# A change to a kernel

A Trainium2 kernel in raw Bass for eight cores. Each change is traced through the code before it is run; then its result is given, and at the end why.

## The inputs

From the reference program:

~~~python
D_MODEL = 1024
BATCH = 8
SEQ = 2048
DEPTH = 1
N_HEADS_A = 8
HEAD_DIM_A = 64
V_DIM_A = 2 * HEAD_DIM_A
QK_WIDTH = N_HEADS_A * 2 * HEAD_DIM_A
ATTN_WIDTH = N_HEADS_A * V_DIM_A
Q_BLOCK = 128
N_GROUPS_B = 8
CHUNK = 128
GMLP_WIDTH = 1024
GROUP_DIM_B = GMLP_WIDTH // N_GROUPS_B
N_BUCKETS = 32
MAX_DISTANCE = 128
D_FF = 2816
N_SUBLAYERS = 3
N_BRANCHES = 2
EPS = 1e-6
COL_Q = 0
COL_K = COL_Q + QK_WIDTH
COL_V = COL_K + QK_WIDTH
COL_U = COL_V + ATTN_WIDTH
COL_GV = COL_U + GMLP_WIDTH
COL_GATE = COL_GV + GMLP_WIDTH
IN_COLS = COL_GATE + N_BRANCHES * D_MODEL
kernel_name = "hybrid_diffattn_gmlp_macaron_adaln"
def setup_inputs(seed: int = 0) -> dict:
    key = jax.random.key(seed)
    ks = jax.random.split(key, 32)
    f32 = jnp.float32
    L, D = DEPTH, D_MODEL
    def nrm(k, shape, fan_in):
        return jax.random.normal(k, shape, f32) * (fan_in ** -0.5)
    def gain(k, shape):
        return 1.0 + 0.05 * jax.random.normal(k, shape, f32)
    return {
        "x": jax.random.normal(ks[0], (BATCH, SEQ, D), f32),
        "c": jax.random.normal(ks[1], (BATCH, D), f32),
        "w_ada": nrm(ks[2], (L, D, N_SUBLAYERS * 3 * D), D) * 0.5,
        "b_ada": 0.02 * jax.random.normal(ks[3], (L, N_SUBLAYERS * 3 * D), f32),
        "w_ffn1_gate": nrm(ks[4], (L, D, D_FF), D),
        "w_ffn1_up": nrm(ks[5], (L, D, D_FF), D),
        "w_ffn1_down": nrm(ks[6], (L, D_FF, D), D_FF),
        "w_in": nrm(ks[7], (L, D, IN_COLS), D),
        "q_norm_g": gain(ks[8], (L, HEAD_DIM_A)),
        "k_norm_g": gain(ks[9], (L, HEAD_DIM_A)),
        "lam_q1": 0.1 * jax.random.normal(ks[10], (L, HEAD_DIM_A), f32),
        "lam_k1": 0.1 * jax.random.normal(ks[11], (L, HEAD_DIM_A), f32),
        "lam_q2": 0.1 * jax.random.normal(ks[12], (L, HEAD_DIM_A), f32),
        "lam_k2": 0.1 * jax.random.normal(ks[13], (L, HEAD_DIM_A), f32),
        "subln_g": gain(ks[14], (L, V_DIM_A)),
        "rel_bias_table": 0.5 * jax.random.normal(ks[15], (N_BUCKETS, N_HEADS_A), f32),
        "gmlp_ln_g": gain(ks[16], (L, GMLP_WIDTH)),
        "gmlp_ln_b": 0.02 * jax.random.normal(ks[17], (L, GMLP_WIDTH), f32),
        "w_spatial": nrm(ks[18], (L, N_GROUPS_B, CHUNK, CHUNK), CHUNK),
        "b_spatial": 1.0 + 0.05 * jax.random.normal(ks[19], (L, N_GROUPS_B, CHUNK), f32),
        "w_a_proj": nrm(ks[20], (L, ATTN_WIDTH, D), ATTN_WIDTH),
        "w_b_proj": nrm(ks[21], (L, GMLP_WIDTH, D), GMLP_WIDTH),
        "w_o": nrm(ks[22], (L, D, D), D),
        "w_ffn2_gate": nrm(ks[23], (L, D, D_FF), D),
        "w_ffn2_up": nrm(ks[24], (L, D, D_FF), D),
        "w_ffn2_down": nrm(ks[25], (L, D_FF, D), D_FF),
    }
~~~

## The kernel

This version passes the check below. Parts that the changes do not touch are left out, as marked.

~~~python
import math
import numpy as np
from contextlib import ExitStack
import concourse.bass as bass
import concourse.mybir as mybir
from concourse.bass_utils import run_bass_kernel_spmd
F32 = mybir.dt.float32
BF16 = mybir.dt.bfloat16
U8 = mybir.dt.uint8
AF = mybir.ActivationFunctionType
ALU = mybir.AluOpType
D = 1024
S = 2048
DFF = 2816
NCH = 8
NT = 4
TB = 512
H = 8
EPS = 1e-6
COL_Q, COL_K, COL_V, COL_U, COL_GV, COL_GATE = 0, 1024, 2048, 3072, 4096, 5120
SLOT = 6144
NSLOT = 3
NFG = 11
LAM_INIT = 0.8 - 0.6 * math.exp(-0.3 * 0)
A_BADA = 0
A_GQ = 72
A_GK = 73
A_GSUB = 74
A_LAM = 75
A_ID = A_LAM + 256
A_GSB = A_ID + 128
NA = A_GSB + 128
B_TRI = 0
B_WST = 128
B_LNG = B_WST + 1024
B_LNB = B_LNG + 8
B_BS = B_LNB + 8
NB = B_BS + 1024
def _pk(W, c0, c1):
    n = c1 - c0
    return np.ascontiguousarray(W[:, c0:c1].reshape(8, 128, n).transpose(1, 0, 2).reshape(128, 8 * n))
Q_PLAN = {3: [("u", 0), ("b", 0), ("att", 0), ("att", 2), ("att", 4), ("att", 6), ("a", 2)],
# ... lines 43 to 45 left out
def slice_list():
    order = [("ada", k) for k in range(18)] + [("ffn1", g) for g in range(NFG)]
    order += [(k, i) for k in ("u", "gv") for i in range(2)] + [("b", i) for i in range(4)]
    order += [("att", h) for h in range(H)] + [("a", i) for i in range(4)] + [("wo", i) for i in range(2)]
    return order + [("ffn2", g) for g in range(NFG)]
def slice_size(kind):
    return {"ada": 4096, "ffn1": 6144, "ffn2": 6144, "att": 3072}.get(kind, 4096)
# ... lines 53 to 59 left out
        elif kind in ("ffn1", "ffn2"):
# ... lines 61 to 83 left out
        parts.append(a.astype(np.float32, copy=False))
    return np.ascontiguousarray(np.concatenate(parts, axis=1))
def rel_bucket_np(n):
    n = np.asarray(n)
    max_exact = 16
    nf = np.maximum(n, 1).astype(np.float32)
    large = max_exact + (np.log(nf / np.float32(max_exact)) / np.float32(math.log(128 / max_exact))
                         * np.float32(32 - max_exact)).astype(np.int32)
    large = np.minimum(large, 31)
    return np.where(n < max_exact, n, large)
def build_consts(inp):
    cA = np.zeros((128, NA), np.float32)
    cA[:, A_BADA:A_BADA + 72] = inp["b_ada"][0].reshape(72, 128).T
    cA[:, A_GQ] = np.tile(inp["q_norm_g"][0], 2)
    cA[:, A_GK] = np.tile(inp["k_norm_g"][0], 2)
# ... lines 99 to 118 left out
def slice_offsets():
    offs, o = {}, 0
    for key in slice_list():
        offs[key] = o
        o += slice_size(key[0])
    return offs, o
Q_ORDER = (7, 0, 6, 1, 5, 2, 4, 3)
UNITS = (("q", 3), ("k", 0), ("k", 1), ("k", 2), ("k", 3), ("q", 0), ("q", 2), ("q", 1))
UNIT_RANK = {("q", 3): 1, ("q", 0): 2, ("q", 2): 3, ("q", 1): 4, ("k", 0): 1, ("k", 1): 2, ("k", 2): 3, ("k", 3): 4}
MM_TURNS = (0, 8, 9, 16, 18, 24, 27, 32)
NRM_TURNS = (3, 11, 12, 19, 21, 27, 30, 35)
V_TURNS = (4, 14, 22, 29)
T0 = -20
LAG_T = 6
def attention_steps():
    return [(h, Qb, jp) for h in range(H) for Qb in Q_ORDER for jp in range(Qb + 1)]
def attention_fill():
    fill = {}
    for u in range(8):
        fill.setdefault(T0 + 2 * u, []).append(("mm", 0, u))
        fill.setdefault(T0 + 2 * u + 3, []).append(("nrm", 0, u))
    for u in range(4):
        fill.setdefault(T0 + 1 + 4 * u, []).append(("v", 0, u))
    for h in range(1, H):
        for kind, turns in (("mm", MM_TURNS), ("nrm", NRM_TURNS), ("v", V_TURNS)):
            for u, t in enumerate(turns):
                fill.setdefault(36 * (h - 1) + t, []).append((kind, h, u))
    return fill
def ring_table(order, banks):
    bank, before = {}, {}
    for n, key in enumerate(order):
        bank[key] = banks[n % len(banks)]
        before[key] = order[n - len(banks)] if n >= len(banks) else None
    return bank, before
def ffn1_steps():
    out = [("sq", 0), ("sum", 0), ("rs", 0), ("sq", 1), ("sum", 1), ("rs", 1)]
    out += [("ada", k) for k in range(4)] + [("nt", 0), ("G", 0, 0), ("G", 0, 1), ("nt", 1)]
    out += [("sq", 2), ("sum", 2), ("rs", 2), ("G", 1, 0), ("G", 1, 1), ("nt", 2)]
    out += [("sq", 3), ("sum", 3), ("rs", 3), ("G", 2, 0), ("G", 2, 1), ("nt", 3), ("G", 3, 0), ("G", 3, 1)]
    out += [("ada", 4), ("ada", 5)]
    halves = [("D", i, p) for i in range(44) for p in range(2)]
    at = 0
    def down():
        nonlocal at
        key = halves[at]
        out.append(key)
        at += 1
        i, p = key[1:]
        if p == 1 and 7 <= i <= 40 and (i - 7) % 3 == 0:
            out.append(("ada", 6 + (i - 7) // 3))
        if p == 1 and i >= 40:
            if i > 40:
                out.append(("sum", 4 + i - 41))
                out.append(("rs", 4 + i - 41))
            if i > 41:
                out.append(("mod", 4 + i - 42))
            if i < 43:
                out.append(("sq", 4 + i - 40))
    down()
    down()
    for i in range(4, 44):
        out.append(("G", i, 0))
        down()
        if i < 8:
            down()
        out.append(("G", i, 1))
        down()
    while at < 88:
        down()
    return out
def ffn2_steps():
    out = [("mod", 9), ("G", 0, 0), ("sqh", 11, 0), ("G", 0, 1), ("sqh", 11, 1)]
    for i in range(44):
        for p in range(2):
            if i < 43:
                out.append(("G", i + 1, p))
            out.append(("D", i, p))
            if (i, p) == (0, 1):
                out += [("sum", 11), ("rs", 11), ("mod", 10)]
            if (i, p) == (1, 0):
                out.append(("mod", 11))
    return out
def ffn_banks(steps):
    ring = []
    for key in steps:
        if key[0] == "D":
            ring += [("down", key[1], 4 * key[2] + d) for d in range(4)]
        elif key[0] in ("sum", "ada"):
            ring.append(key)
    return ring_table(ring, (4, 5, 6, 7))
def gmlp_steps():
    out = []
    for n in range(8):
        out += [("u", n), ("sq7", n)]
        if n == 3:
            out.append(("mod", 6))
            out.append(("mask",))
    for tt in range(16):
        for half in range(2):
            if tt < 12:
                out.append(("u", 8 + 2 * tt + half))
            out.append(("gv", tt, half))
        if tt == 0:
            out += [("sum", 7), ("rs", 7)]
        if tt == 1:
            out += [("bsm",), ("mod", 7)]
        if tt >= 1:
            out.append(("nv", tt - 1))
        if tt >= 13:
            out.append(("b", tt - 13))
        if tt >= 2:
            out.append(("f", tt - 2))
    out += [("nv", 15), ("b", 3), ("f", 14), ("b", 4), ("f", 15)]
    t = T0
    for n in range(5, 32):
        out.append(("b", n))
        if 13 <= n < 31:
            out.append(("turn", t))
            t += 1
    while t < 0:
        out.append(("turn", t))
        t += 1
    return out
def last_steps(NS):
    out = []
    for n in range(8):
        out.append(("turn", NS + n))
        if n % 2 == 0:
            out.append(("ag", n // 2))
    for n in range(32):
        out.append(("ay", n))
        if n + 4 < 32:
            out.append(("ag", n + 4))
    return out
def build_program():
    nc = bass.Bass("TRN2", target_bir_lowering=False)
    offs, WTOT = slice_offsets()
    steps = attention_steps()
    NS = len(steps)
    fill = attention_fill()
    block_of = {}
    for s, (h, Qb, jp) in enumerate(steps):
        if jp == Qb:
            block_of[s] = len(block_of)
    p_order = []
    for t in range(T0, NS + 8):
        p_order += fill.get(t, [])
        if t - LAG_T in block_of:
            p_order.append(("T", block_of[t - LAG_T]))
    F_STEPS = (ffn1_steps(), ffn2_steps())
    G_STEPS = gmlp_steps()
    A_STEPS = last_steps(NS)
    fbank, fbefore = zip(*(ffn_banks(s) for s in F_STEPS))
    pbank, pbefore = ring_table(p_order, (6, 7))
    fixes = []
    nfix = 0
    for h, Qb, jp in steps:
        nfix += 2 if jp == Qb else 1 if jp == Qb - 1 else 0
        fixes.append(nfix)
    xT_d = nc.dram_tensor("xT", [D, S], F32, kind="ExternalInput").ap()
    cv_d = nc.dram_tensor("cv", [128, 8], F32, kind="ExternalInput").ap()
    cA_d = nc.dram_tensor("cA", [128, NA], F32, kind="ExternalInput").ap()
    cB_d = nc.dram_tensor("cB", [128, NB], F32, kind="ExternalInput").ap()
    cC_d = nc.dram_tensor("cC", [32, 264], F32, kind="ExternalInput").ap()
    wb_d = nc.dram_tensor("wblob", [128, WTOT], F32, kind="ExternalInput").ap()
    out_d = nc.dram_tensor("outT", [D, S], F32, kind="ExternalOutput").ap()
    scr_h = nc.dram_tensor("ebscr", [8, 384], BF16, kind="Internal")
    xs_d = nc.dram_tensor("xspill", [NT, 128, 8 * TB], F32, kind="Internal").ap()
    xT_v = xT_d.rearrange("(c p) t -> p c t", p=128)
    out_v = out_d.rearrange("(c p) t -> p c t", p=128)
    with ExitStack() as st:
        def sem(name):
            return st.enter_context(nc.semaphore(name))
        ARENA = 212000
        arena = st.enter_context(nc.sbuf_tensor("arena", [128, ARENA], U8))
        psum = st.enter_context(nc.psum_tensor("psum", [128, 8, 512], F32))
        def view(off, dtype, n):
            nb = n * (4 if dtype == F32 else 2)
            assert off % 4 == 0 and off + nb <= ARENA, (off, nb)
            return arena[:, off:off + nb].bitcast(dtype)
        class Room:
            def __init__(self, at, end):
                self.at, self.end = at, end
            def take(self, dtype, n):
                v = view(self.at, dtype, n)
                self.at += ((n * (4 if dtype == F32 else 2) + 3) // 4) * 4
                assert self.at <= self.end, (self.at, self.end)
                return v
        X_OFF, H_OFF, W_OFF = 0, 65536, 98304
        C_OFF = W_OFF + 36864
        P_OFF = C_OFF + 9216
        U_OFF = P_OFF + 32768
        xb = [view(X_OFF + T * 16384, F32, 8 * TB).rearrange("p (c t) -> p c t", c=8) for T in range(NT)]
        hb = [view(H_OFF + T * 8192, BF16, 8 * TB).rearrange("p (c t) -> p c t", c=8) for T in range(NT)]
        def h_tok(kc, t0, n):
            return hb[t0 // TB][:, kc, t0 % TB:t0 % TB + n]
        fslot = [view(W_OFF + i * 12288, BF16, 6144) for i in range(3)]
        qslot = [view(W_OFF + i * 8192, BF16, 4096) for i in range(4)]
        ada_w = [view((H_OFF if k < 4 else P_OFF) + 8192 * (k % 4), BF16, 4096) for k in range(18)]
        q_place = {key: (s, n) for s, keys in Q_PLAN.items() for n, key in enumerate(keys)}
        room = Room(C_OFF, P_OFF)
# ... lines 320 to 335 left out
        lv = cA[:, A_LAM:A_LAM + 256]
        neg_lam = lamw[:, 4:5]
        gq = cA[:, A_GQ:A_GQ + 1]
        gk = cA[:, A_GK:A_GK + 1]
# ... lines 340 to 342 left out
            def __init__(self, at):
                r = Room(at, at + 32768)
                self.sq = [r.take(BF16, TB) for _ in range(8)]
                self.tmp = [r.take(F32, TB) for _ in range(2)]
                self.rs = [r.take(F32, TB) for _ in range(4)]
                self.sg = [r.take(F32, TB) for _ in range(2)]
                self.hid = [r.take(BF16, 2 * TB).rearrange("p (j t) -> p j t", j=2) for _ in range(4)]
# ... lines 350 to 373 left out
        VW = 130
        vhs = [room.take(BF16, 16 * VW).rearrange("p (t e) -> p t e", e=VW) for _ in range(2)]
        Eb = [room.take(BF16, 1024).rearrange("p (m q) -> p m q", m=2) for _ in range(4)]
        tb_ = [room.take(F32, 128) for _ in range(4)]
        odb = [room.take(F32, 256).rearrange("p (s e) -> p s e", s=2) for _ in range(3)]
        ogb = [room.take(F32, 256).rearrange("p (s e) -> p s e", s=2) for _ in range(3)]
        onb = [room.take(BF16, 256).rearrange("p (s e) -> p s e", s=2) for _ in range(4)]
# ... lines 381 to 432 left out
        s_ba = sem("ln_aggregates")
        s_le = sem("ln_variances")
        s_lr = sem("ln_rs")
        s_lb = sem("ln_bias")
        s_vn = sem("ln_normed")
        s_f = sem("spatial_mm")
        s_fs = sem("spatial_scaled")
        s_gu = sem("spatial_gated")
        s_gb = sem("b_gate_mm")
        s_yb = sem("b_proj_mm")
        s_tb = sem("b_gate_tanh")
        s_mb = sem("b_gated")
        s_S = sem("scores_mm")
        s_E = sem("exps")
        s_fix = sem("bias_mults")
        s_PV = sem("pv_mm")
        s_qkm = sem("qk_mm")
        s_qf = sem("qk_copied")
        s_psq = sem("qk_squares")
        s_pst = sem("qk_sums")
        s_pln = sem("qk_logs")
        s_plr = sem("qk_rs")
        s_qn = sem("q_written")
        s_kn = sem("k_written")
        s_vm = sem("v_mm")
        s_v = sem("v_written")
        s_rc = sem("softmax_recips")
        s_rn = sem("second_factors")
        s_t2 = sem("second_map_scaled")
        s_od = sem("maps_subtracted")
        s_oq = sem("subln_squares")
        s_oe = sem("subln_means")
        s_or = sem("subln_rs")
        s_og = sem("subln_gained")
        s_on = sem("subln_scaled")
        s_tr = sem("transposes")
        s_a = sem("attention_written")
        s_ga = sem("a_gate_mm")
        s_ya = sem("a_proj_mm")
        s_tg = sem("a_gate_tanh")
        s_my = sem("a_gated")
        s_m = sem("merged")
        s_o = sem("out_proj_mm")
        s_xo = sem("out_proj_added")
        s_out = sem("out_stored")
        def q_loaded(key):
            slot, n = q_place[key]
            return s_wq[slot], 16 * (n + 1)
        def q_slot(key):
            return qslot[q_place[key][0]]
        def f_slot(f, g):
            return (g + 2 * f) % 3
        def f_loaded(f, g):
            return s_wf[f_slot(f, g)], 16 * ((0, (4, 4, 3)[f_slot(f, g)])[f] + g // 3 + 1)
        def w8(ap, n):
            return ap.rearrange("p (k n) -> p k n", k=n)
        def qk_done(n):
            h, u = divmod(n, 8)
            what, T = UNITS[u]
            return (s_qn if what == "q" else s_kn), 4 * h + UNIT_RANK[UNITS[u]]
        def sp_program(sp):
            sp.dma_start(out=cA[:], in_=cA_d).then_inc(s_const, 16)
# ... lines 495 to 513 left out
            sp.dma_start(out=cBs[:], in_=cB_d).then_inc(s_cB, 16)
            sp.wait_ge(s_a, 64)
            for T in range(NT):
                sp.wait_ge(s_xs[T], 16)
# ... lines 518 to 525 left out
        def pool_ada(pool, k):
            if k >= 8:
                pool.wait_ge(s_ada, k - 3)
            pool.dma_start(out=ada_w[k][:], in_=wb_d[:, offs[("ada", k)]:offs[("ada", k)] + 4096]).then_inc(s_adaw[k % 4], 16)
        def pool_ffn(pool, f, g):
            o = offs[(("ffn1", "ffn2")[f], g)]
            sl, sm = fslot[f_slot(f, g)], s_wf[f_slot(f, g)]
            if (f, g) == (0, 0):
                pool.dma_start(out=sl[:, 0:4096], in_=wb_d[:, o:o + 4096]).then_inc(sm, 16)
                return
            if g >= 3:
                pool.wait_ge(s_down[f], 32 * (g - 2))
            pool.dma_start(out=sl[:], in_=wb_d[:, o:o + 6144]).then_inc(sm, 16)
        def pool_q(pool, key):
            n = slice_size(key[0])
            pool.dma_start(out=q_slot(key)[:, 0:n], in_=wb_d[:, offs[key]:offs[key] + n]).then_inc(q_loaded(key)[0], 16)
        def pool_norm(pool, N):
            k, T = divmod(N, 4)
            ro = norm_room[k]
            pool.wait_ge(s_rs, N + 1)
            for c in range(NCH):
                n = 8 * (N - 4) + c
                if n >= 2:
                    pool.wait_ge(s_h, n - 1)
                pool.tensor_tensor(ro.tmp[n % 2][:], xb[T][:, c, :], ro.rs[N % 4][:], ALU.mult).then_inc(s_nx, 1)
        def pool_ln(pool, tt):
            sta = stb[tt % 3]
            if tt >= 3:
                pool.wait_ge(s_vn, tt - 2)
            pool.wait_ge(s_lr, tt + 1)
            pool.tensor_scalar(sta[:, 16:17], sta[:, 12:13], sta[:, 15:16], -1.0, ALU.mult, ALU.mult).then_inc(s_lb, 1)
        def pool_turn(pool, t):
            for kind, h, u in fill.get(t - 2, []):
                if kind == "nrm" and UNITS[u][0] == "k":
                    n = 8 * h + u
                    T = UNITS[u][1]
# ... lines 562 to 564 left out
                    pool.tensor_tensor(kTs[h % 2][:, T * TB:(T + 1) * TB], qfb[n % 4][:], plrb[n % 3][:],
                                       ALU.mult).then_inc(s_kn, 1)
            for kind, h, u in fill.get(t, []):
                if kind == "mm":
                    n = 8 * h + u
                    pool.wait_ge(s_qf, n + 1)
                    if n >= 3:
                        pool.wait_ge(s_pst, n - 2)
                    pool.tensor_tensor(psqb[n % 3][:], qfb[n % 4][:], qfb[n % 4][:], ALU.mult).then_inc(s_psq, 1)
            if t - 2 in block_of:
                q = block_of[t - 2]
                pool.wait_ge(s_od, 2 * q + 2)
                pool.tensor_tensor(ogb[q % 3][:], odb[q % 3][:], gsb2, ALU.mult).then_inc(s_og, 1)
            if t - 4 in block_of:
                q = block_of[t - 4]
                rs = ssb[q % 4][:, 4:6]
                pool.wait_ge(s_or, q + 1)
# ... lines 582 to 584 left out
                pool.tensor_tensor(onb[q % 4][:], ogb[q % 3][:],
                                   bass.AP(rs.tensor, rs.offset, [list(rs.ap[0]), [1, 2], [0, 128]]),
                                   ALU.mult).then_inc(s_on, 1)
            if t >= 0 and t % 36 == 0 and 2 <= t // 36 + 2 < H:
                h = t // 36 + 2
                pool.wait_ge(s_vm, 4 * (h - 1))
# ... lines 591 to 603 left out
        def pool_program(pool):
# ... lines 605 to 678 left out
            for g in range(3, NFG):
                pool_ffn(pool, 1, g)
        def pe_norm(pe, N, bank):
            ro = norm_room[N // 4]
            for c in range(NCH):
                pe.wait_ge(s_sq, 8 * N + c + 1)
                mm = pe.matmul(psum[:, bank, :], ones_b[:], ro.sq[c][:], start=(c == 0), stop=(c == NCH - 1))
            mm.then_inc(s_sum, 1)
        def pe_ring_free(pe, f, key):
# ... lines 688 to 693 left out
            elif old[0] == "down":
                pe.wait_ge(s_res[f], 8 * old[1] + old[2] + 1)
            elif old[0] == "ada":
                pe.wait_ge(s_mod, old[1] + 1)
            else:
                pe.wait_ge(s_ln, old[1] + 1)
        def pe_ada(pe, k):
            key = ("ada", k)
# ... lines 702 to 712 left out
        def pe_gate_up(pe, f, i, j):
# ... lines 714 to 716 left out
            if T == 0 and j == 0:
                pe.wait_ge(*f_loaded(f, g))
            if g == 0 and j == 0:
                if f == 0:
                    pe.wait_ge(s_h1, 8 * (T + 1))
                else:
                    pe.wait_ge(s_h, 32 + 8 * (T + 1))
            if i > 0:
# ... lines 725 to 738 left out
        def pe_down(pe, f, i, part):
# ... lines 740 to 744 left out
            for d in range(4 * part, 4 * part + 4):
                bank = fbank[f][("down", i, d)]
                pe_ring_free(pe, f, ("down", i, d))
                for jj in range(2):
                    mm = pe.matmul(psum[:, bank, :], wd[:, jj, d * 128:(d + 1) * 128], hid[:, jj, :],
                                   start=(jj == 0), stop=(jj == 1))
                mm.then_inc(s_down[f], 1)
        def pe_ffn(pe, f):
            for key in F_STEPS[f]:
                if key[0] == "sum":
                    pe_ring_free(pe, f, key)
                    pe_norm(pe, key[1], fbank[f][key])
                elif key[0] == "ada":
                    pe_ada(pe, key[1])
                elif key[0] == "G":
                    pe_gate_up(pe, f, key[1], key[2])
                elif key[0] == "D":
                    pe_down(pe, f, key[1], key[2])
        def pe_u(pe, n):
# ... lines 764 to 770 left out
            if n >= 2:
                pe.wait_ge(s_u, n - 1)
            else:
                pe.wait_ge(s_silu[0], 88)
            for kc in range(NCH):
# ... lines 776 to 778 left out
        def pe_gv(pe, tt, half):
# ... lines 780 to 786 left out
            if n >= 2:
                pe.wait_ge(s_gv, n - 1)
            else:
                pe.wait_ge(s_res[0], 352)
                pe.wait_ge(s_mod, 18)
# ... lines 792 to 796 left out
        def pe_spatial(pe, tt):
            pe.wait_ge(s_vn, tt + 1)
            for fi in range(2):
                n = 2 * tt + fi
                if n >= 2:
                    pe.wait_ge(s_fs, 4 * (n - 1))
                else:
                    pe.wait_ge(s_bg, 8)
                for gg in range(4):
# ... lines 806 to 809 left out
        def pe_b(pe, n):
# ... lines 811 to 815 left out
            if n >= 2:
                pe.wait_ge(s_tb, n - 1)
            else:
                pe.wait_ge(s_hid[0], 88)
            for kc in range(NCH):
# ... lines 821 to 823 left out
            if n >= 2:
                pe.wait_ge(s_mb, n - 1)
            else:
                pe.wait_ge(s_u, 31 + n)
            pe.wait_ge(s_gu, 8 * (T + 1))
# ... lines 829 to 837 left out
                    pe_gv(pe, key[1], key[2])
                elif key[0] == "sum":
                    pe.wait_ge(s_res[0], 352)
                    pe.wait_ge(s_mod, 18)
                    pe_norm(pe, 7, 6)
                elif key[0] == "bsm":
                    pe.wait_ge(s_wm, 8)
                    pe.wait_ge(s_ln, 8)
                    for half in range(2):
                        pe.matmul(psum[:, 6 + half, :], ones_b[:], wTm[:, 4 * half:4 * half + 4, :],
                                  start=True, stop=True).then_inc(s_bsm, 1)
                elif key[0] == "f":
                    pe_spatial(pe, key[1])
                elif key[0] == "b":
                    pe_b(pe, key[1])
                elif key[0] == "turn":
                    if key[1] == T0:
                        pe.wait_ge(s_fs, 128)
                    pe_turn(pe, key[1])
        def pe_pbank_free(pe, key):
            old = pbefore[key]
            if old is None:
                return
            if old[0] == "mm":
                pe.wait_ge(s_qf, 8 * old[1] + old[2] + 1)
            elif old[0] == "nrm":
                pe.wait_ge(s_pln, 8 * old[1] + old[2] + 1)
            elif old[0] == "v":
                pe.wait_ge(s_v, 4 * old[1] + old[2] + 1)
            else:
                pe.wait_ge(s_a, old[1] + 1)
        def pe_projection(pe, key):
            kind, h, u = key
            bank = pbank[key]
            if kind == "mm":
                what, T = UNITS[u]
                sl = q_slot(("att", h))
                w = w8(sl[:, 0:1024] if what == "q" else sl[:, 1024:2048], 8)
                if u == 0:
                    pe.wait_ge(*q_loaded(("att", h)))
                pe_pbank_free(pe, key)
                for kc in range(NCH):
                    mm = pe.matmul(psum[:, bank, :], w[:, kc, :], hb[T][:, kc, :],
                                   start=(kc == 0), stop=(kc == NCH - 1))
                mm.then_inc(s_qkm, 1)
            elif kind == "nrm":
                n = 8 * h + u
                pe.wait_ge(s_psq, n + 1)
                pe_pbank_free(pe, key)
                pe.matmul(psum[:, bank, :], bo_b[:], psqb[n % 3][:], start=True, stop=True).then_inc(s_pst, 1)
            else:
                w = w8(q_slot(("att", h))[:, 2048:3072], 8)
                pe_pbank_free(pe, key)
                for tt in range(4):
                    t0 = (u * 4 + tt) * 128
                    for kc in range(NCH):
                        mm = pe.matmul(psum[:, bank, tt * 128:(tt + 1) * 128], h_tok(kc, t0, 128),
                                       w[:, kc, :], start=(kc == 0), stop=(kc == NCH - 1))
                mm.then_inc(s_vm, 1)
        def pe_scores(pe, s):
            h, Qb, jp = steps[s]
            qT, kT = qTs[h % 2], kTs[h % 2]
            q0 = Qb * 256
            bank = 2 * (s % 2)
            pe.wait_ge(s_qn, 4 * h + UNIT_RANK[("q", Qb // 2)])
            pe.wait_ge(s_kn, 4 * h + UNIT_RANK[("k", jp // 2)])
            if s >= 2:
                pe.wait_ge(s_E, s - 1)
            else:
                pe.wait_ge(s_mb, 32)
                pe.wait_ge(s_tb, 32)
            for jj in range(2):
                qs = 128 if (jp == Qb and jj == 1) else 0
                k0 = (2 * jp + jj) * 128
                for m in range(2):
                    mm = pe.matmul(psum[:, bank + m, jj * 256:jj * 256 + 256 - qs],
                                   kT[64 * m:64 * m + 64, k0:k0 + 128],
                                   qT[64 * m:64 * m + 64, q0 + qs:q0 + 256], start=True, stop=True)
            mm.then_inc(s_S, 1)
        def pe_values(pe, s):
            h, Qb, jp = steps[s]
            vh, E = vhs[h % 2], Eb[s % 4]
            diag = jp == Qb
            pe.wait_ge(s_E, s + 1)
            if Qb - jp <= 1:
                pe.wait_ge(s_fix, fixes[s])
            pe.wait_ge(s_v, 4 * h + jp // 2 + 1)
            if s == 0:
                pe.wait_ge(s_gv, 32)
                pe.wait_ge(s_set, 7)
            elif jp == 0:
                pe.wait_ge(s_od, 2 * block_of[s - 1] + 2)
            for sub in range(2):
                for jj in range(2):
                    if diag and jj > sub:
                        continue
                    c0 = jj * 256 + sub * 128 - (128 if (diag and jj == 1) else 0)
                    for m in range(2):
                        mm = pe.matmul(psum[:, 4 + sub, m * 129:m * 129 + 129], E[:, m, c0:c0 + 128],
                                       vh[:, 2 * jp + jj, 0:129],
                                       start=(jp == 0 and jj == 0 and m == 0), stop=(diag and jj == sub),
                                       skip_group_check=True)
            mm.then_inc(s_PV, 1)
        def pe_turn(pe, t):
            if 0 <= t + 2 < NS:
                pe_scores(pe, t + 2)
            for key in fill.get(t, []):
                pe_projection(pe, key)
            if t - LAG_T in block_of:
                q = block_of[t - LAG_T]
                key = ("T", q)
                pt = psum[:, pbank[key], 0:128].bitcast(BF16)
                pe.wait_ge(s_on, q + 1)
                pe_pbank_free(pe, key)
                for sub in range(2):
                    mm = pe.transpose(pt[:, sub * 128:(sub + 1) * 128], onb[q % 4][:, sub, :], idb[:])
                mm.then_inc(s_tr, 1)
            if 0 <= t < NS:
                pe_values(pe, t)
        def pe_last(pe):
            for key in A_STEPS:
                if key[0] == "turn":
                    pe_turn(pe, key[1])
                    continue
                n = key[1]
                i, T, dd = n // 8, (n % 8) // 2, n % 2
                w = q_slot(("a", i))
                if key[0] == "ag":
                    if n % 8 == 0:
                        pe.wait_ge(*q_loaded(("a", i)))
                    if n >= 4:
                        pe.wait_ge(s_tg, n - 3)
                    else:
                        pe.wait_ge(s_E, NS)
                    wg = w8(w[:, 2048:4096], 8)
                    for kc in range(NCH):
                        mm = pe.matmul(psum[:, n % 4, :], wg[:, kc, dd * 128:(dd + 1) * 128], hb[T][:, kc, :],
                                       start=(kc == 0), stop=(kc == NCH - 1))
                    mm.then_inc(s_ga, 1)
                else:
                    if n == 0:
                        pe.wait_ge(s_a, 64)
                    if n >= 2:
                        pe.wait_ge(s_my, n - 1)
                    else:
                        pe.wait_ge(s_od, 128)
                    wp = w8(w[:, 0:2048], 8)
                    for kc in range(NCH):
# ... lines 986 to 988 left out
        def pe_out(pe):
            for n in range(32):
# ... lines 991 to 996 left out
                if n >= 4:
                    pe.wait_ge(s_xo, n - 3)
                else:
                    pe.wait_ge(s_my, 32)
                for kc in range(NCH):
                    mm = pe.matmul(psum[:, 4 + n % 4, :], w[:, kc, (d % 4) * 128:(d % 4 + 1) * 128],
                                   mbuf[:, kc, T * TB:(T + 1) * TB], start=(kc == 0), stop=(kc == NCH - 1))
                mm.then_inc(s_o, 1)
                if d == 7 and T > 0:
                    pe.wait_ge(s_tg, 32)
                    pe.wait_ge(s_ln, 7 + T)
                    pe_norm(pe, 7 + T, 0)
        def pe_program(pe):
            pe.wait_ge(s_const, 48)
            pe.matmul(psum[0:8, 7, 0:256], cC[0:32, 0:8], cC[0:32, 8:264], start=True, stop=True).then_inc(s_ebm, 1)
            pe.wait_ge(s_set, 3)
            pe_ffn(pe, 0)
            pe_gmlp(pe)
            for t in range(NS):
                pe_turn(pe, t)
            pe_last(pe)
            pe_out(pe)
            pe_ffn(pe, 1)
        def act_squares(act, N, cs):
            k, T = divmod(N, 4)
            ro = norm_room[k]
            if cs[0] == 0:
                if k == 0:
                    act.wait_ge(s_x[T], 16)
                elif k == 1:
                    act.wait_ge(s_res[0], 8 * (40 + T) + 8)
                else:
                    act.wait_ge(s_xo, 8 * T + 8)
                    if T == 0:
# ... lines 1031 to 1033 left out
            for c in cs:
                act.activation(ro.sq[c][:], xb[T][:, c, :], AF.Square).then_inc(s_sq, 1)
        def act_rs(act, N, bank):
            ro = norm_room[N // 4]
            rs = ro.rs[N % 4]
            act.wait_ge(s_sum, N + 1)
            if 4 <= N < 8:
                act.wait_ge(s_nt, 8 * (N - 3))
            act.activation(rs[:], psum[:, bank, :], AF.Ln, bias=EPS, scale=1.0 / D).then_inc(s_ln, 1)
            act.wait_ge(s_ln, N + 1)
            act.activation(rs[:], rs[:], AF.Exp, scale=-0.5).then_inc(s_rs, 1)
        def act_h(act, T):
            ro, sh = norm_room[0], norm_sh[0]
            act.wait_ge(s_der, 1)
            act.wait_ge(s_ada, 4)
            for c in range(NCH):
                n = 8 * T + c
                act.wait_ge(s_nt, n + 1)
                act.activation(hb[T][:, c, :], ro.tmp[n % 2][:], AF.Identity, bias=sh[:, c:c + 1]).then_inc(s_h1, 1)
# ... lines 1053 to 1068 left out
        def act_gmlp(act):
            act.wait_ge(s_ada, 18)
            for key in G_STEPS:
# ... lines 1072 to 1080 left out
                elif key[0] == "gv":
# ... lines 1082 to 1084 left out
                    if tt == 0:
                        act.wait_ge(s_cB, 16)
                    if half == 0 and tt >= 2:
                        act.wait_ge(s_vn, tt - 1)
                        act.wait_ge(s_ba, tt - 1)
# ... lines 1090 to 1160 left out
        def act_out(act):
            for T in range(NT):
                if T > 0:
                    act_rs(act, 7 + T, 0)
                if T < 3:
                    act_squares(act, 8 + T, range(8))
# ... lines 1167 to 1181 left out
        def dve_mod(dve, k):
# ... lines 1183 to 1185 left out
            if k == 3:
                dve.wait_ge(s_mod, 4)
                dve.tensor_scalar(der[:, 0:8], modT[:, 8:16], 1.0, None, ALU.add).then_inc(s_der, 1)
            elif k == 5:
                dve.wait_ge(s_mod, 6)
                dve.tensor_scalar(der[:, 8:16], modT[:, 16:24], 0.5, None, ALU.mult).then_inc(s_der, 1)
            elif k == 11:
                dve.wait_ge(s_mod, 12)
                dve.tensor_scalar(der[:, 16:24], modT[:, 32:40], 1.0, None, ALU.add).then_inc(s_der, 1)
                dve.tensor_scalar(der[:, 40:48], modT[:, 40:48], 0.5, None, ALU.mult).then_inc(s_der, 1)
            elif k == 17:
                dve.wait_ge(s_mod, 18)
                dve.tensor_scalar(der[:, 24:32], modT[:, 56:64], 1.0, None, ALU.add).then_inc(s_der, 1)
                dve.tensor_scalar(der[:, 32:40], modT[:, 64:72], 0.5, None, ALU.mult).then_inc(s_der, 1)
        def dve_first_norm(dve, T):
            ro, sc = norm_room[0], norm_sc[0]
            dve.wait_ge(s_rs, T + 1)
            dve.wait_ge(s_der, 1)
            for c in range(NCH):
                n = 8 * T + c
                if n >= 2:
                    dve.wait_ge(s_h1, n - 1)
                dve.scalar_tensor_tensor(ro.tmp[n % 2][:], xb[T][:, c, :], sc[:, c:c + 1], ro.rs[T][:],
                                         ALU.mult, ALU.mult).then_inc(s_nt, 1)
        def dve_norm(dve, N):
            k, T = divmod(N, 4)
            ro, sc, sh = norm_room[k], norm_sc[k], norm_sh[k]
            dve.wait_ge(s_der, (1, 3, 5)[k])
            if k == 1:
                dve.wait_ge(s_up[0], 2 * (40 + T) + 2)
            else:
                dve.wait_ge(s_ga, 32)
            for c in range(NCH):
                n = 8 * (N - 4) + c
                dve.wait_ge(s_nx, n + 1)
                dve.tensor_scalar(hb[T][:, c, :], ro.tmp[n % 2][:], sc[:, c:c + 1], sh[:, c:c + 1],
                                  ALU.mult, ALU.add).then_inc(s_h, 1)
        def dve_hid(dve, f, i, j):
            ro = fr[f]
            n = 2 * i + j
            dve.wait_ge(s_silu[f], n + 1)
            dve.wait_ge(s_up[f], n + 1)
            if f == 0 and n == 0:
                dve.wait_ge(s_ebw, 16)
            if i >= 4 and j == 0:
                dve.wait_ge(s_down[f], 8 * (i - 3))
            dve.tensor_tensor(ro.hid[i % 4][:, j, :], ro.sg[j][:], psum[:, 2 + j, :], ALU.mult).then_inc(s_hid[f], 1)
        def dve_residual(dve, f, i, part):
            T = i % 4
            if f == 0 and i < 4 and part == 0:
                dve.wait_ge(s_x[T], 16)
                dve.wait_ge(s_der, 2)
            for d in range(4 * part, 4 * part + 4):
                dve.wait_ge(s_down[f], 8 * i + d + 1)
                if i >= 4 and d == 0:
                    dve.wait_ge(s_res[f], 8 * (i - 3))
                dve.scalar_tensor_tensor(xb[T][:, d, :], psum[:, fbank[f][("down", i, d)], :], ffn_hg[f][:, d:d + 1],
                                         xb[T][:, d, :], ALU.mult, ALU.add).then_inc(s_res[f], 1)
        def dve_ffn(dve, f):
            for key in F_STEPS[f]:
                if key[0] == "ada":
                    dve_mod(dve, key[1])
                elif key[0] == "nt":
                    dve_first_norm(dve, key[1])
                elif key[0] == "mod":
                    dve_norm(dve, key[1])
                elif key[0] == "G":
                    dve_hid(dve, f, key[1], key[2])
                elif key[0] == "D":
                    dve_residual(dve, f, key[1], key[2])
        def dve_spatial(dve, tt):
            for fi in range(2):
# ... lines 1258 to 1261 left out
                for gg in range(4):
                    g = 4 * fi + gg
                    dve.scalar_tensor_tensor(tmpb[fi][:, gg * 128:(gg + 1) * 128],
                                             psum[:, 6 + fi, gg * 128:(gg + 1) * 128], lng_c[:, g:g + 1],
                                             bs_bc[:, g * 128:(g + 1) * 128], ALU.mult, ALU.add).then_inc(s_fs, 1)
                dve.wait_ge(s_fs, 4 * (n + 1))
                dve.wait_ge(s_u, 8 * (tt // 4) + 8)
                part = gu[:, 4 * fi:4 * fi + 4, tt * 128:(tt + 1) * 128]
                dve.tensor_tensor(part, part, tmpb[fi][:].rearrange("p (g t) -> p g t", g=4),
                                  ALU.mult).then_inc(s_gu, 1)
        def dve_gmlp(dve):
            for key in G_STEPS:
                if key[0] == "mod":
                    dve_norm(dve, key[1])
                elif key[0] == "mask":
                    dve.wait_ge(s_cB, 16)
                    for g in range(8):
                        dve.tensor_tensor(wTm[:, g, :], wst[:, g, :], tri, ALU.mult).then_inc(s_wm, 1)
                elif key[0] == "bsm":
                    for half in range(2):
                        dve.wait_ge(s_bsm, half + 1)
                        for gg in range(4):
                            g = 4 * half + gg
                            part = bs_bc[:, g * 128:(g + 1) * 128]
                            dve.scalar_tensor_tensor(part, psum[:, 6 + half, gg * 128:(gg + 1) * 128],
                                                     lnb_c[:, g:g + 1], part, ALU.mult, ALU.add).then_inc(s_bg, 1)
                    dve.wait_ge(s_bg, 8)
                elif key[0] == "gv":
                    tt, half = key[1:]
                    sta = stb[tt % 3]
                    dve.wait_ge(s_gv, 2 * tt + half + 1)
                    if half == 0 and tt >= 3:
                        dve.wait_ge(s_vn, tt - 2)
                    dve.bn_stats(sta[:, half * 6:(half + 1) * 6],
# ... lines 1296 to 1301 left out
                elif key[0] == "b":
# ... lines 1303 to 1307 left out
                        dve.wait_ge(s_sum, 8)
                        dve.wait_ge(s_down[0], 352)
                    dve.scalar_tensor_tensor(mbuf[:, 2 * i + dd, T * TB:(T + 1) * TB], tbr[n % 3][:], 1.0,
                                             psum[:, n % 2, :], ALU.add, ALU.mult).then_inc(s_mb, 1)
                elif key[0] == "turn":
                    if key[1] == T0:
                        for T in range(NT):
                            dve.wait_ge(s_xs[T], 16)
                        dve.wait_ge(s_vn, 16)
                        dve.wait_ge(s_f, 32)
                        dve.wait_ge(s_gu, 32)
                        for b in range(2):
                            dve.memset(vhs[b][:, :, 128:129], 1.0).then_inc(s_set, 1)
                        dve.wait_ge(s_eb, 16 * 128)
                    dve_turn(dve, key[1])
        def dve_bias(dve, s):
            h, Qb, jp = steps[s]
            if Qb - jp > 1:
                return
            dve.wait_ge(s_E, s + 1)
            for c0, w0, wd in ((0, 0, 256), (256, 0, 128)) if jp == Qb else ((256, 128, 128),):
                a = EB2[:, h, w0:w0 + wd]
                bias = bass.AP(a.tensor, a.offset, [list(a.ap[0]), [0, 2], list(a.ap[1])])
                part = Eb[s % 4][:, :, c0:c0 + wd]
                dve.tensor_tensor(part, part, bias, ALU.mult).then_inc(s_fix, 1)
        def dve_block(dve, q):
            rc = rcb[q % 4]
            dve.reciprocal(rc[:, 0:4].rearrange("p (s m) -> p s m", s=2),
                           psum[:, 4:6, 128:258:129]).then_inc(s_rc, 1)
            dve.wait_ge(s_rc, q + 1)
            dve.tensor_scalar(rc[:, 4:6], rc[:, 1:4:2], neg_lam, None, ALU.mult).then_inc(s_rn, 1)
            dve.wait_ge(s_rn, q + 1)
            for sub in range(2):
                n = 2 * q + sub
                dve.tensor_scalar(tb_[n % 4][:], psum[:, 4 + sub, 129:257], rc[:, 4 + sub:5 + sub], None,
                                  ALU.mult).then_inc(s_t2, 1)
            if q >= 3:
                dve.wait_ge(s_og, q - 2)
            for sub in range(2):
                n = 2 * q + sub
                dve.wait_ge(s_t2, n + 1)
                dve.scalar_tensor_tensor(odb[q % 3][:, sub, :], psum[:, 4 + sub, 0:128],
                                         rc[:, 2 * sub:2 * sub + 1], tb_[n % 4][:],
                                         ALU.mult, ALU.add).then_inc(s_od, 1)
        def dve_turn(dve, t):
            if 0 <= t + 1 < NS:
                dve_bias(dve, t + 1)
            if t - 1 in block_of:
                dve.wait_ge(s_PV, t)
                dve_block(dve, block_of[t - 1])
            if t - 2 in block_of:
                q = block_of[t - 2]
                for sub in range(2):
                    dve.wait_ge(s_od, 2 * q + sub + 1)
                    if q >= 4:
                        dve.wait_ge(s_on, q - 3)
                    if q >= 1:
                        dve.wait_ge(s_oq, 2 * q + sub - 1)
                    dve.scalar_tensor_tensor(junkb[sub][:], odb[q % 3][:, sub, :], 1.0 / 128, odb[q % 3][:, sub, :],
                                             ALU.mult, ALU.mult,
                                             accum_out=ssb[q % 4][:, sub:sub + 1]).then_inc(s_oq, 1)
            for kind, h, u in fill.get(t - 2, []):
                if kind == "nrm" and UNITS[u][0] == "q":
                    n = 8 * h + u
                    T = UNITS[u][1]
                    dve.wait_ge(s_plr, n + 1)
                    if h >= 2:
                        dve.wait_ge(s_S, 36 * (h - 1))
                    dve.scalar_tensor_tensor(qTs[h % 2][:, T * TB:(T + 1) * TB], qfb[n % 4][:], gqk[:, 0:1],
                                             plrb[n % 3][:], ALU.mult, ALU.mult).then_inc(s_qn, 1)
            for key in fill.get(t, []):
                kind, h, u = key
                if kind == "mm":
                    n = 8 * h + u
                    dve.wait_ge(s_qkm, n + 1)
                    if n >= 4:
                        dve.wait_ge(*qk_done(n - 4))
                    dve.tensor_copy(qfb[n % 4][:], psum[:, pbank[key], :]).then_inc(s_qf, 1)
                elif kind == "v":
                    dve.wait_ge(s_vm, 4 * h + u + 1)
                    if h >= 2:
                        dve.wait_ge(s_PV, 36 * (h - 1))
                    dve.tensor_copy(vhs[h % 2][:, u * 4:(u + 1) * 4, 0:128],
                                    psum[:, pbank[key], :].rearrange("p (t e) -> p t e", e=128)).then_inc(s_v, 1)
            if t - LAG_T in block_of:
                q = block_of[t - LAG_T]
                h, Qb = q // 8, Q_ORDER[q % 8]
                dve.wait_ge(s_tr, q + 1)
                if q == 0:
                    dve.wait_ge(s_yb, 32)
                dve.tensor_copy(bufA[:, h, Qb * 256:(Qb + 1) * 256],
                                psum[:, pbank[("T", q)], 0:128].bitcast(BF16)).then_inc(s_a, 1)
        def dve_last(dve):
            for key in A_STEPS:
                if key[0] == "turn":
                    dve_turn(dve, key[1])
                elif key[0] == "ay":
                    n = key[1]
                    i, T, dd = n // 8, (n % 8) // 2, n % 2
                    part = mbuf[:, 2 * i + dd, T * TB:(T + 1) * TB]
                    if n == 0:
                        dve.wait_ge(s_mb, 32)
                    dve.wait_ge(s_tg, n + 1)
                    dve.wait_ge(s_ya, n + 1)
                    dve.scalar_tensor_tensor(tya[n % 2][:], tga[n % 4][:], 1.0, psum[:, 4 + n % 2, :],
                                             ALU.add, ALU.mult).then_inc(s_my, 1)
                    dve.wait_ge(s_my, n + 1)
                    dve.tensor_tensor(part, tya[n % 2][:], part, ALU.add).then_inc(s_m, 1)
        def dve_out(dve):
            for n in range(32):
                T, d = divmod(n, 8)
                dve.wait_ge(s_o, n + 1)
                if d == 0:
                    dve.wait_ge(s_xr[T], 16)
                dve.scalar_tensor_tensor(xb[T][:, d, :], psum[:, 4 + n % 4, :], g1h[:, d:d + 1], xb[T][:, d, :],
                                         ALU.mult, ALU.add).then_inc(s_xo, 1)
                if n == 23:
                    dve_norm(dve, 8)
        def dve_program(dve):
# ... lines 1427 to 1433 left out
            dve.tensor_copy(idb[:], cA[:, A_ID:A_ID + 128])
            dve.tensor_tensor(gqk[:], gq, gk, ALU.mult)
            dve.tensor_scalar(gsb[:], cA[:, A_GSB:A_GSB + 128], 1.0 - LAM_INIT, None, ALU.mult)
            dve.tensor_tensor(lamtmp[:, 0:64], lv[:, 0:64], lv[:, 64:128], ALU.mult).then_inc(s_lam, 1)
            dve.tensor_tensor(lamtmp[:, 64:128], lv[:, 128:192], lv[:, 192:256], ALU.mult).then_inc(s_lam, 1)
            dve.wait_ge(s_lam, 2)
            dve.reduce_sum(lamw[:, 0:1], lamtmp[:, 0:64], mybir.AxisListType.X).then_inc(s_lam, 1)
# ... lines 1441 to 1443 left out
            dve.wait_ge(s_lam, 5)
            dve.tensor_scalar(lamw[:, 4:5], lamw[:, 4:5], -LAM_INIT, None, ALU.add).then_inc(s_lam, 1)
            dve_ffn(dve, 0)
            dve_gmlp(dve)
# ... lines 1448 to 1459 left out
_CACHE = {}
# ... lines 1461 to 1477 left out
~~~

## The check

Each version is built for the chip and then run in the instruction-level simulator with its race detector on. The run must end, and the outputs must be finite and agree with the reference within bounds. A version can fail by a data race, a semaphore race, a deadlock, NaN or inf, wrong values, a read of memory that it has not written, or a refusal by the build. The simulator fills memory that was never written with NaN and refuses most reads of bytes that still belong to an earlier tile.

## Change 1, to the kernel above

~~~diff
--- before.py
+++ after.py
@@ -269,7 +269,7 @@
     G_STEPS = gmlp_steps()
     A_STEPS = last_steps(NS)
     fbank, fbefore = zip(*(ffn_banks(s) for s in F_STEPS))
-    pbank, pbefore = ring_table(p_order, (6, 7))
+    pbank, pbefore = ring_table(p_order, (7,))
     fixes = []
     nfix = 0
     for h, Qb, jp in steps:
@@ -457,7 +457,6 @@
         s_vm = sem("v_mm")
         s_v = sem("v_written")
         s_rc = sem("softmax_recips")
-        s_rn = sem("second_factors")
         s_t2 = sem("second_map_scaled")
         s_od = sem("maps_subtracted")
         s_oq = sem("subln_squares")
@@ -925,15 +924,17 @@
             if s == 0:
                 pe.wait_ge(s_gv, 32)
                 pe.wait_ge(s_set, 7)
-            elif jp == 0:
-                pe.wait_ge(s_od, 2 * block_of[s - 1] + 2)
+            q = block_of[s + Qb - jp]
             for sub in range(2):
+                n = 2 * q + sub
+                if jp == 0 and n >= 3:
+                    pe.wait_ge(s_od, n - 2)
                 for jj in range(2):
                     if diag and jj > sub:
                         continue
                     c0 = jj * 256 + sub * 128 - (128 if (diag and jj == 1) else 0)
                     for m in range(2):
-                        mm = pe.matmul(psum[:, 4 + sub, m * 129:m * 129 + 129], E[:, m, c0:c0 + 128],
+                        mm = pe.matmul(psum[:, 4 + n % 3, m * 129:m * 129 + 129], E[:, m, c0:c0 + 128],
                                        vh[:, 2 * jp + jj, 0:129],
                                        start=(jp == 0 and jj == 0 and m == 0), stop=(diag and jj == sub),
                                        skip_group_check=True)
@@ -1332,21 +1333,17 @@
                 dve.tensor_tensor(part, part, bias, ALU.mult).then_inc(s_fix, 1)
         def dve_block(dve, q):
             rc = rcb[q % 4]
-            dve.reciprocal(rc[:, 0:4].rearrange("p (s m) -> p s m", s=2),
-                           psum[:, 4:6, 128:258:129]).then_inc(s_rc, 1)
-            dve.wait_ge(s_rc, q + 1)
-            dve.tensor_scalar(rc[:, 4:6], rc[:, 1:4:2], neg_lam, None, ALU.mult).then_inc(s_rn, 1)
-            dve.wait_ge(s_rn, q + 1)
-            for sub in range(2):
-                n = 2 * q + sub
-                dve.tensor_scalar(tb_[n % 4][:], psum[:, 4 + sub, 129:257], rc[:, 4 + sub:5 + sub], None,
-                                  ALU.mult).then_inc(s_t2, 1)
             if q >= 3:
                 dve.wait_ge(s_og, q - 2)
             for sub in range(2):
                 n = 2 * q + sub
+                bank = 4 + n % 3
+                dve.reciprocal(rc[:, 2 * sub:2 * sub + 2], psum[:, bank, 128:258:129]).then_inc(s_rc, 1)
+                dve.wait_ge(s_rc, n + 1)
+                dve.tensor_scalar(tb_[n % 4][:], psum[:, bank, 129:257], rc[:, 2 * sub + 1:2 * sub + 2], neg_lam,
+                                  ALU.mult, ALU.mult).then_inc(s_t2, 1)
                 dve.wait_ge(s_t2, n + 1)
-                dve.scalar_tensor_tensor(odb[q % 3][:, sub, :], psum[:, 4 + sub, 0:128],
+                dve.scalar_tensor_tensor(odb[q % 3][:, sub, :], psum[:, bank, 0:128],
                                          rc[:, 2 * sub:2 * sub + 1], tb_[n % 4][:],
                                          ALU.mult, ALU.add).then_inc(s_od, 1)
         def dve_turn(dve, t):
~~~

### Trace

1. The diff, hunk by hunk.
 - `ring_table(p_order, (7,))`: the projection, norm and transpose ring shrinks from banks 6 and 7 to bank 7, so `pbefore[key]` becomes the key immediately before.
 - `s_rn` is removed.
 - `pe_values`: the wait `s_od >= 2*block_of[s-1]+2` is replaced by a per-sub wait `s_od >= n-2`, with n = 2q+sub. The bank `4+sub` becomes `4+n%3` (banks 4, 5, 6).
 - `dve_block`: the wait on `s_og` moves to the top. One reciprocal for both subs becomes one per sub, with `s_rc` counted by n. The factor `rc[:, 4:6]` goes, and `tensor_scalar` takes two pointer scalars.

2. Does each step of a block find the same accumulators? `q = block_of[s + Qb - jp]` indexes the step where jp reaches Qb. For head 0, Qb=7, s=0..7 all give block_of[7]=0, so n=0,1 and banks 4,5. s=8 (Qb=0) gives q=1, n=2,3, banks 6,4. s=9..15 (Qb=6) gives q=2, n=4,5, banks 5,6. The last block is q=63, n=126,127, banks 4,5 (126%3=0). The DVE uses `bank = 4 + n % 3` with the same n, so both sides agree.

3. Is a bank overwritten before its old tile is read? Tile n reuses the bank of n-3. `s_od` rises once per tile, in tile order, so tile n-3 is finished at n-2. That is the quoted wait. n=3 waits for 1, n=5 for 3, n=127 for 125. The increment sits on the last PSUM reader. The two earlier readers of that bank finish first, because `wait_ge(s_rc, n+1)` and `wait_ge(s_t2, n+1)` precede the final subtraction. While the DVE reads tile n-2, the PE writes tile n, which is in another bank, so the collision the Trainium skill describes on its PSUM page does not arise.

4. Do the accumulate bits survive? `start` holds at jp=0, jj=0, m=0, once per tile. It clears the whole bank, and the m=1 columns 129..257 then find clear bits and overwrite, as the skill's PSUM page states for a flagless matmul. Each sub has its own bank, so neither start clears the other's sums. Later steps with jp>0 add.

5. Who owned bank 6 before tile n=2? n=2 has no `s_od` wait. The last earlier users were norm 7 (`pe_norm(pe, 7, 6)`), read by ACT, and then the `bsm` and spatial matmuls, read by the DVE. At `key[1] == T0` the PE runs `pe.wait_ge(s_fs, 128)`, which covers every spatial read of banks 6 and 7. The first spatial use of bank 6 followed `s_bg` 8, and the `bsm` matmuls waited for `s_ln` 8. No ring key owns bank 6 now. Tiles 0 and 1 keep `s_gv` 32 and `s_set` 7.

6. Do later phases clash with bank 6 or 7? The `ay` matmuls in banks 4 and 5 wait for `s_od` 128, which is all 64 blocks times 2, and for `s_a` 64. The `pe_out` banks 4..7 come after those waits and `s_my` 32. Every accumulator and every transpose has been read by then.

7. The DVE arithmetic: `psum[:, bank, 128:258:129]` selects columns 128 and 257, the two denominators. They land in rc[2sub] and rc[2sub+1]. Then tb = O1·rc[2sub+1]·neg_lam, and od = O0·rc[2sub] + tb. This equals the old product with the factors regrouped. Both pointer scalars are fp32 [128,1], so they have the same dtype, as the skill's VectorE page requires of two scalars. Only one tensor input comes from PSUM in each op. The RAW steps have their semaphore waits, rc by `s_rc` n+1 and tb by `s_t2` n+1.

8. Counts: `s_rc` now reaches 128, and its one printed waiter uses n+1. `rcb[q%4]` and `tb_[n%4]` come round after four and two blocks. Between those, `dve_turn` waits on `s_od` for the older block at turn e+2, while block q+2 starts several turns later (ends 7, 8, 15, 17, 23, 26, 31, 35). The earlier `s_og` wait asks only for pool work on block q-3.

9. Can the accumulator waits cycle? At PE turn 9, n=5 waits for `s_od` 3. DVE turn 9 runs bias(10), then waits `s_PV` 9, then block 1. Exp 10 needs scores 10, issued at PE turn 8, and `s_PV` 9 follows values(8), also turn 8. Nothing from PE turn 9 is needed. At turn 8, n=3 needs tile 0 from DVE turn 8, whose `s_PV` 8 was met in PE turn 7.

10. Can the one-bank ring cycle through the DVE? Head turns are mm 0,8,9,16,18,24,27,32; nrm 3,11,12,19,21,27,30,35; v 4,14,22,29. Transposes fall at 1,5,13,14,21,23,29,32 (mod 36). Same-turn neighbours are 14 (v, T), 21 (nrm, T), 27 (mm, nrm), 29 (v, T) and 32 (mm, T). At 14, T waits for `s_v` of that turn's v. DVE turn 14 copies v before the T copy, and its bias(15) needs scores from turn 13. At 32, T waits for `s_qf` of mm 7, which needs `qk_done` of unit 3, normed at turn 21. At 27, nrm 5 waits for `s_qf` of mm 6, and DVE block(s=26) needs values(26), already issued. Across turns, v at 14 waits for T of turn 13, copied in DVE turn 13. These close.

11. Can it cycle through ACT? At turn 21 the T waits for `s_pln` of nrm 4 issued in the same turn, and in the lead-in turn T0+5, v 1 waits for nrm 1 likewise. The lead-in has no scores before t=-2. At turn 21 the PE has issued scores 23. If ACT took that Ln only after exp 24, whose scores belong to PE turn 22, the two would lock. The Ln lines sit in `act_turn`, which is left out. The old ring held turn 22's v on the same nrm, after scores 24, so it does not settle this. The printed consumers take `s_plr` at t-2, which leaves room for an Ln at turn t. No printed line shows a cycle.

12. Ring evacuation: after nrm, the next writer waits for `s_pln` 8h+u+1; after mm `s_qf`; after v `s_v`; after T `s_a`. Each counter rises in fill order, and one occupant at a time means no shared bank between ACT and DVE. `p_order` is fill then T per turn, which matches `pe_turn`.

13. Weighing: the accumulators, counts, operands and bank handovers close on printed lines. The riskiest new access is the PE's write of tile n into the bank of n-3, closed by `pe.wait_ge(s_od, n - 2)`. The residual risk is the place of ACT's Ln relative to the exps at turn 21, which would show as a deadlock. The forecast is a pass.

Verdict before the run: it passes the check (chance of passing: 77 in 100).

### Result

The version passed the check.

## Why change 1 passed

A near version failed with a data race:

~~~text
PsumBankConflict: PSUM bank conflict (core 0): DVE READ(psum) and the earlier PE WRITE(psum) both use PSUM bank 5, partitions 0-31, and nothing orders them: the earlier instruction is PE instruction #4382 and engine DVE is only synchronized with PE instructions through #4378.
Prior Instruction I-5536 :  PE Matmult out=[dt.float32@psum_set+2689:[[4096, 128], [1, 129]]] in=[dt.bfloat16@arena_set+9622:[[106000, 128], [1, 129]], dt.bfloat16@arena_set+15168:[[106000, 128], [1, 128]]] start_tensor_calc=False stop_tensor_calc=False tile_size=(128, 128) tile_position=(0, 0) 
[cut]
~~~

From that version to this one:

~~~diff
--- before.py
+++ after.py
@@ -264,4 +264,6 @@
     for t in range(T0, NS + 8):
         p_order += fill.get(t, [])
+        if t - LAG_T in block_of:
+            p_order.append(("T", block_of[t - LAG_T]))
     F_STEPS = (ffn1_steps(), ffn2_steps())
     G_STEPS = gmlp_steps()
@@ -860,6 +862,8 @@
             elif old[0] == "nrm":
                 pe.wait_ge(s_pln, 8 * old[1] + old[2] + 1)
+            elif old[0] == "v":
+                pe.wait_ge(s_v, 4 * old[1] + old[2] + 1)
             else:
-                pe.wait_ge(s_v, 4 * old[1] + old[2] + 1)
+                pe.wait_ge(s_a, old[1] + 1)
         def pe_projection(pe, key):
             kind, h, u = key
@@ -943,8 +947,8 @@
             if t - LAG_T in block_of:
                 q = block_of[t - LAG_T]
-                pt = psum[:, 4 + q % 3, 258:386].bitcast(BF16)
+                key = ("T", q)
+                pt = psum[:, pbank[key], 0:128].bitcast(BF16)
                 pe.wait_ge(s_on, q + 1)
-                if q >= 3:
-                    pe.wait_ge(s_a, q - 2)
+                pe_pbank_free(pe, key)
                 for sub in range(2):
                     mm = pe.transpose(pt[:, sub * 128:(sub + 1) * 128], onb[q % 4][:, sub, :], idb[:])
@@ -1390,5 +1394,5 @@
                     dve.wait_ge(s_yb, 32)
                 dve.tensor_copy(bufA[:, h, Qb * 256:(Qb + 1) * 256],
-                                psum[:, 4 + q % 3, 258:386].bitcast(BF16)).then_inc(s_a, 1)
+                                psum[:, pbank[("T", q)], 0:128].bitcast(BF16)).then_inc(s_a, 1)
         def dve_last(dve):
             for key in A_STEPS:
~~~

The easiest break was PSUM bank ownership: the accumulators now rotate through `4 + n % 3`, while transposes are written by the PE and read by the DVE.

The near version put transposes in `psum[:, 4 + q % 3, 258:386]`, inside accumulator banks. Element 2689 is 2560 + 129, so the named PE write is the m=1 map in bank 5. `start_tensor_calc=False` fits a pv matmul. The message does not name the DVE line. The read is the `s_a` copy: it is the only DVE line that the repair changes, and for every block after block 0 it waits only `s_tr`. That count covers the transposes (likely #4378), not the pv matmuls after them in `pe_turn`. Block 1 fits: turn 14, bank 5, while step 14 fills tile 4, also bank 5. The fourth matmul there is jj=1, m=1, which is #4382 if 4378 is the last transpose.

Disjoint columns do not help. The message's rule is the bank, and the PSUM page of the Trainium skill says that two engines on one bank and quadrant collide.

Here `pbank[key]` puts transposes in bank 7 by `ring_table(p_order, (7,))`. The next occupant waits through `pe_pbank_free`, after a transpose on `pe.wait_ge(s_a, old[1] + 1)`. Accumulators reuse a bank only after `pe.wait_ge(s_od, n - 2)`.

The trace in hindsight. The forecast was right. Steps 2, 3, 5 and 12 decided it: accumulators in banks 4 to 6, ring in bank 7, each reuse behind a wait. No step compared a transpose copy with a pv write directly; the separation follows from those steps.

Step 9 is false in "DVE turn 9 runs bias(10)": step 10 has Qb=6 and jp=1, and 6 - 1 = 5 exceeds 1, so `dve_bias` returns without a wait. The conclusion stands.

Step 7's "fp32" for the scalars rested on the left-out declarations of `rcb` and `lamw`. Step 11 left ACT's order open in the left-out `act_turn`; the pass settles that no deadlock arose there in the simulator. A run on a chip: not run.

To carry over. When accumulators are rotated over more PSUM banks, check that every other PE-written, DVE-read tile, such as a transpose, sits in another bank or waits both ways; separate columns of one bank are not enough.
